# A change to a kernel

A Trainium2 kernel in Tile. Each change is traced through the code before it is run; then its result is given, and at the end why.

## The inputs

From the reference program:

~~~python
D_MODEL = 1024
BATCH = 1
SEQ = 1024
DEPTH = 2
CTX_LEN = 256
GRID_W = 64
ROPE_BASE = 10000.0
Q_BLOCK = 128
EPS = 1e-6
D_MIX = D_MODEL
SSD_WIDTH = D_MIX // 2
SSD_HEAD_DIM = 64
SSD_HEADS = SSD_WIDTH // SSD_HEAD_DIM
SSD_GROUPS = 2
SSD_STATE = 128
SSD_CHUNK = 128
CONV_K = 5
XBC_DIM = SSD_WIDTH + 2 * SSD_GROUPS * SSD_STATE
GQA_WIDTH = D_MIX // 4
GQA_HEAD_DIM = 64
GQA_HEADS = GQA_WIDTH // GQA_HEAD_DIM
GQA_KV_HEADS = GQA_HEADS // 2
DIFF_WIDTH = D_MIX // 4
DIFF_V_DIM = 64
DIFF_HEADS = DIFF_WIDTH // DIFF_V_DIM
DIFF_QK_DIM = DIFF_V_DIM // 2
IN_SPLITS = (
    ("xbc", XBC_DIM), ("z", SSD_WIDTH), ("dt", 2 * SSD_HEADS),
    ("gq", GQA_HEADS * GQA_HEAD_DIM), ("gk", GQA_KV_HEADS * GQA_HEAD_DIM),
    ("gv", GQA_KV_HEADS * GQA_HEAD_DIM), ("gg", GQA_WIDTH),
    ("dq", 2 * DIFF_HEADS * DIFF_QK_DIM), ("dk", 2 * DIFF_HEADS * DIFF_QK_DIM),
    ("dv", DIFF_HEADS * DIFF_V_DIM), ("dg", DIFF_WIDTH),
)
IN_COLS = sum(s for _, s in IN_SPLITS)
~~~

The reference program's inputs, by name, type and shape:

~~~text
x: float32 [1, 1024, 1024]
c: float32 [1, 1024]
ctx: float32 [1, 256, 1024]
c_ctx: float32 [1024]
w_mod: float32 [2, 1024, 3072]
b_mod: float32 [2, 3072]
g_pre: float32 [2, 1024]
g_post: float32 [2, 1024]
w_in: float32 [2, 1024, 3344]
conv_w: float32 [2, 5, 1024]
conv_b: float32 [2, 1024]
a_log_fwd: float32 [2, 8]
a_log_bwd: float32 [2, 8]
dt_bias_fwd: float32 [2, 8]
dt_bias_bwd: float32 [2, 8]
d_skip: float32 [2, 8]
ssd_norm_g: float32 [2, 512]
q_norm_g: float32 [2, 64]
k_norm_g: float32 [2, 64]
diff_lambda: float32 [2, 4, 32]
diff_norm_g: float32 [2, 64]
w_out: float32 [2, 1024, 1024]
~~~

## The kernel

This version passes the check below. Parts that the changes do not touch are left out, as marked.

~~~python
import math
from contextlib import ExitStack
import concourse.bass as bass
import concourse.tile as tile
from concourse import mybir
from concourse._compat import with_exitstack
F32 = mybir.dt.float32
F32R = mybir.dt.float32r
I32 = mybir.dt.int32
AF = mybir.ActivationFunctionType
ALU = mybir.AluOpType
AX = mybir.AxisListType
PSUM = bass.MemoryType.PSUM
DRAM = bass.MemoryType.DRAM
DEPTH = 2
P = 128
KT = 8
NT = 10
T = NT * P
EPS = 1e-6
DSCALE = 32 ** -0.5
PK = {}
# ... lines 23 to 28 left out
NPK = _o
NPM = PK["convw"][0]
TOUT = 1
LEAD = 24
WB, RB, T2B = 9, 3, 2
NSC, NTP, NPO, NXO = 2, 2, 2, 2
FOFF = 0
QB, PFB, PHB, LAG, PTB = 1, 2, 3, 3, 10
FILL = (1.0, 0.8)
@with_exitstack
def block_kernel(ctx: ExitStack, tc: tile.TileContext, tok, cvec, wmod, pack,
                 wtok, wdt, wT, wout, ropeg, roped, masks, out):
    nc = tc.nc
    V, S_, G, TE, SY = nc.vector, nc.scalar, nc.gpsimd, nc.tensor, nc.sync
    def pool(name, bufs=1, **kw):
        return tc.tile_pool(name=name, bufs=bufs, reuse_waits="tile", **kw)
    cp = ctx.enter_context(pool("const"))
    dp = ctx.enter_context(tc.tile_pool(name="scratch", bufs=1, space=DRAM))
    small = ctx.enter_context(pool("small", 2))
    cv = cp.tile([P, KT, 2], F32, name="cv")
    SY.dma_start(cv, cvec)
    ones = cp.tile([P, P], F32, name="ones")
    SY.dma_start(ones, masks[3])
    ident = cp.tile([P, P], F32, name="ident")
    SY.dma_start(ident, masks[0])
    pm = []
    for l in range(DEPTH):
        pm_ = cp.tile([P, NPM], F32, name=f"pm{l}")
        SY.dma_start(pm_, pack[l][:, 0:NPM])
        pm.append(pm_)
    mge = cp.tile([P, P], F32, name="mge")
    mle = cp.tile([P, P], F32, name="mle")
    ii = cp.tile([32, 16], F32, name="ii")
    fold = cp.tile([P, 64], F32, name="fold")
    def load_consts():
        SY.dma_start(ii, masks[4][0:32, 0:16])
        SY.dma_start(mge, masks[1])
        SY.dma_start(mle, masks[2])
        SY.dma_start(fold, masks[5][:, 0:64])
    def rsqrt(x, shape, tag, pl=None):
        pl = pl or small
        yi = pl.tile(shape, I32, name="nri", tag=f"nri{tag}")
        V.tensor_scalar(yi, x.bitcast(I32), 1, None, op0=ALU.logical_shift_right)
        yj = pl.tile(shape, I32, name="nrj", tag=f"nrj{tag}")
        V.tensor_scalar(yj, yi, -1.0, float(0x5F3759DF), op0=ALU.mult, op1=ALU.add)
        y = yj.bitcast(F32)
        t = pl.tile(shape, F32, name="nrt", tag=f"nrt{tag}")
        r = pl.tile(shape, F32, name="nrr", tag=f"nrr{tag}")
# ... lines 77 to 82 left out
    def lo_part(eng, out_, full, hi):
        eng.tensor_tensor(out_, full, hi.bitcast(F32), op=ALU.subtract)
    def cs(c):
        return slice(c * P, (c + 1) * P)
    cth = cp.tile([P, KT, 2], F32, name="cth")
    s2 = cp.tile([P, KT, 2], F32, name="s2")
# ... lines 89 to 91 left out
    mA = [cp.tile([P, KT, 2], F32, name=f"mA{l}") for l in range(DEPTH)]
    mB = [cp.tile([P, KT, 2], F32, name=f"mB{l}") for l in range(DEPTH)]
    mG = [cp.tile([P, KT, 2], F32, name=f"mG{l}") for l in range(DEPTH)]
    def modulation(l, part, mp, mpp, tag, step, wtag, wbufs, rtag):
        def pk_of(n):
            a, b = PK[n]
            return pm[l][:, a:b].unsqueeze(2).to_broadcast([P, KT, 2])
        rows = []
        for hf in range(2):
            ps = mpp.tile([2, 512], F32, name="mps", tag=tag)
            for k in range(KT):
                w = mp.tile([P, 512], F32, name="wm", tag=wtag, bufs=wbufs)
# ... lines 104 to 107 left out
            row = mp.tile([2, 512], F32, name="mrow", tag=rtag, bufs=2)
            V.tensor_copy(row, ps)
            rows.append(row)
        ps = mpp.tile([P, KT, 2], F32, name="mpt", tag=tag)
# ... lines 112 to 122 left out
    d_h = dp.tile([8, P, T], F32, name="h1")
    rnext = cp.tile([P, NT], F32, name="rnext")
    BLK = ((256, 512), (0, 256), (768, 512))
    def broadcast_row(pl, ps, r, n):
        dg = pl.tile([P, 512], F32, name="diag", tag="diag", bufs=1)
        for j in range(n):
            V.tensor_scalar(dg[:, cs(j)], ident, r[:, j:j + 1], None, op0=ALU.mult)
        TE.matmul(ps[:, :n * P], ones, dg[:, :n * P], start=True, stop=True)
    us = ExitStack()
    u = None
    def u_tile(l, k, c0, n, hr, x, eng):
        side = 1 if c0 == 0 else 0
        S_.activation(x[:, :n], hr[:, :n], AF.Identity, scale=mA[l][:, k, side:side + 1],
                      bias=mB[l][:, k, side:side + 1])
        uh = u[:, 0, k, c0:c0 + n]
        V.tensor_copy(uh, x[:, :n])
        lo_part(eng, u[:, 1, k, c0:c0 + n], x[:, :n], uh)
    def stats(acc, n, pp, tag, bufs=2):
        ps = pp.tile([P, 4], F32, name="stt", tag=tag, bufs=bufs)
        for j in range(n // P):
            for i in range(2):
                TE.matmul(ps[:, j:j + 1], acc[:, i, cs(j)], ones[:, 0:1], start=i == 0, stop=i == 1)
        ms = small.tile([P, 4], F32, name="oms")
        V.tensor_scalar(ms[:, :n // P], ps[:, :n // P], 1.0 / 1024, EPS, op0=ALU.mult, op1=ALU.add)
        return rsqrt(ms[:, :n // P], [P, n // P], f"o{n}")
    def spread(r, n, pp, tag, rtag, pl, bufs=2):
        ps = pp.tile([P, 512], F32, name="bps", tag=tag, bufs=bufs)
        broadcast_row(pl, ps, r, n // P)
        rb = pl.tile([P, 512], F32, name="rb", tag=rtag)
        S_.copy(rb[:, :n], ps[:, :n])
        return rb
    def square_sum(pl, acc, x, n, j):
        if j < 2:
            S_.activation(acc[:, j, :n], x[:, :n], AF.Square)
        else:
            sq = pl.tile([P, 512], F32, name="sq", tag="sq", bufs=2)
            S_.activation(sq[:, :n], x[:, :n], AF.Square)
            (V if j % 2 else G).tensor_tensor(acc[:, j % 2, :n], acc[:, j % 2, :n], sq[:, :n], op=ALU.add)
    u = us.enter_context(pool("u0", side="right")).tile([P, 2, KT, T], F32R, name="u")
    def start():
        hts, wms = {}, {}
        def load_tok(bi):
            c0, n = BLK[bi]
            m = 1024 // n
            for k in range(0, KT, m):
                if bi == 0:
                    ht = spA.tile([P, m, n], F32, name="ht", tag="ht", bufs=4)
                else:
                    ht = sp0.tile([P, m, n], F32, name="ht", tag="wm", bufs=12)
                SY.dma_start(ht, tok[:, k:k + m, c0:c0 + n])
                for i in range(m):
                    hts[(bi, k + i)] = ht[:, i]
        def load_mod(q):
            for part in (1, 0):
                w = sp0.tile([P, KT, P], F32, name="wm", tag="wm", bufs=12)
                SY.dma_start(w, wmod[0, :, :, part * 1024 + q * P:part * 1024 + q * P + P])
                wms[(q, part)] = w
        def normalise(bi):
            c0, n = BLK[bi]
            acc = sp0.tile([P, 2, 512], F32, name="acc", tag="acc", bufs=2)
            for k in range(KT):
                square_sum(sp0, acc, hts[(bi, k)], n, k)
            rb = spread(stats(acc, n, spp0, "stt", 1), n, spp0, "bps", "rb", sp0, 1)
            for k in range(KT):
                ht = hts[(bi, k)]
                (G if k % 4 == 3 else V).tensor_tensor(ht, ht, rb[:, :n], op=ALU.mult)
        def mod_tile(q):
            for part in (1, 0):
                w = wms[(q, part)]
                ps = spp0.tile([2, P], F32, name="mps", tag="mps")
                for k in range(KT):
                    TE.matmul(ps, s2[:, k, :], w[:, k], start=k == 0, stop=k == KT - 1)
                row = sp0.tile([2, P], F32, name="mrow", tag="mrow", bufs=2)
                S_.copy(row, ps)
                pt = spp0.tile([P, 2], F32, name="mpt", tag="mpt", bufs=1)
                TE.transpose(pt, row, ident[0:2, 0:2])
                def of(n):
                    return pm[0][:, PK[n][0] + q:PK[n][0] + q + 1].to_broadcast([P, 2])
# ... lines 201 to 204 left out
        def units(bi, ks):
            c0, n = BLK[bi]
            for k in ks:
                x = sp0.tile([P, 512], F32, name="x", tag="x", bufs=3)
                u_tile(0, k, c0, n, hts[(bi, k)], x, G if k % 2 else V)
# ... lines 210 to 229 left out
    def out_mm(ps, n, ys, wa, wb, k, first, end):
        TE.matmul(ps[:, :n], wa[:, k], ys[k][:, 0, :n], start=first, stop=False)
        TE.matmul(ps[:, :n], wa[:, k], ys[k][:, 1, :n], start=False, stop=False)
        TE.matmul(ps[:, :n], wb[:, k], ys[k][:, 0, :n], start=False, stop=end)
    def make_finish(l, y7, w7, d_op, hsrc):
        last = l == DEPTH - 1
        c2, n2 = BLK[2]
        def u_next(un, pw, bi, xs=None):
            c0, n = BLK[bi]
            rb = spread(rnext[:, c0 // P:(c0 + n) // P], n, pw, "xo", "rb", un)
            for k in range(KT):
                if xs is None:
                    ht = un.tile([P, 512], F32, name="ut", tag="ut", bufs=4)
                    SY.dma_start(ht[:, :n], d_h[k, :, c0:c0 + n])
                else:
                    ht = xs[k]
                (G if k % 4 == 3 else V).tensor_tensor(ht[:, :n], ht[:, :n], rb[:, :n], op=ALU.mult)
                u_tile(l + 1, k, c0, n, ht, ht, G if k % 2 else V)
                yield
        def end_block(un, pw):
            hs, xs = [], []
            for j in range(8):
                pt = un.tile([P, 512], F32, name="part", tag="part", bufs=2)
                SY.dma_start(pt, d_op[j][:, c2:c2 + n2])
                if j == 0:
                    acc = un.tile([P, 2, 512], F32, name="acc", tag="acc", bufs=1)
                ps = pw.tile([P, 512], F32, name="ops", tag="xe", bufs=4)
                out_mm(ps, n2, [y7], w7[0][:, j:j + 1], w7[1][:, j:j + 1], 0, True, True)
                o = un.tile([P, 512], F32, name="o", tag="o", bufs=8)
                V.tensor_tensor(o, ps, pt, op=ALU.add)
                square_sum(un, acc, o, n2, j)
                xs.append(o)
                yield
            rb = spread(stats(acc, n2, pw, "xo"), n2, pw, "xo", "rb", un)
            acc = un.tile([P, 2, 512], F32, name="acc", tag="acc", bufs=1)
            for j in range(8):
                h = un.tile([P, 512], F32, name="hl", tag="hl", bufs=8 if last else 3)
                SY.dma_start(h, hsrc(j, c2, n2))
                V.scalar_tensor_tensor(xs[j], xs[j], mG[l][:, j, 0:1], rb, op0=ALU.mult, op1=ALU.mult)
                (G if j % 4 == 3 else V).tensor_tensor(xs[j], xs[j], h, op=ALU.add)
                if last:
                    SY.dma_start(out[j, :, c2 - 256:c2 - 256 + n2], xs[j])
                else:
                    SY.dma_start(d_h[j, :, c2:c2 + n2], xs[j])
                    square_sum(un, acc, xs[j], n2, j)
                yield
            if not last:
                V.tensor_copy(rnext[:, c2 // P:(c2 + n2) // P], stats(acc, n2, pw, "xo"))
                for _ in u_next(un, pw, 2, xs):
                    yield
        def finish():
            with pool("ow", 2, space=PSUM) as pw, pool("tail", 2) as un:
                eb = end_block(un, pw)
                if last:
                    for _ in eb:
                        yield
                    return
                for _ in u_next(un, pw, 0):
                    next(eb)
                yield
                for _ in u_next(un, pw, 1):
                    next(eb)
                yield
                for _ in eb:
                    yield
        return finish
    lpool = ctx.enter_context(pool("layer"))
    tail = None
    for l in range(DEPTH):
        last = l == DEPTH - 1
        lam_init = 0.8 - 0.6 * math.exp(-0.3 * l)
        hsrc = (lambda j, c0, n: tok[:, j, c0:c0 + n]) if l == 0 else (lambda j, c0, n: d_h[j, :, c0:c0 + n])
        t0 = 2 if last else 0
        d_dq = dp.tile([P, NT, 2, 4, P], F32R, name=f"dq{l}")
        d_dk = dp.tile([P, NT, 2, 4, P], F32R, name=f"dk{l}")
        d_gq = dp.tile([P, NT, 2, 4, P], F32R, name=f"gq{l}")
        d_gk = dp.tile([2, P, T], F32R, name=f"gk{l}")
        d_v = dp.tile([NT, P, 768], F32R, name=f"v{l}")
        d_gt = dp.tile([NT, P, 512], F32, name=f"gt{l}")
        d_z = dp.tile([NT, P, 512], F32, name=f"z{l}")
        d_acs = dp.tile([2, NT, 8, P], F32, name=f"acs{l}")
        d_xb = dp.tile([NT, P, 2, 384], F32, name=f"xb{l}")
        d_bc = dp.tile([4, P, T], F32, name=f"bc{l}")
        d_yp = dp.tile([NT, P, 512], F32, name=f"yp{l}")
        d_y = dp.tile([8, P, T], F32, name=f"y{l}")
        d_op = dp.tile([8, P, T], F32, name=f"op{l}")
        d_o = dp.tile([8, P, T], F32, name=f"o{l}")
        def lt_(shape, name):
            return lpool.tile(shape, F32, name=f"{name}{l}")
        pk = lt_([P, NPK - NPM], "pk")
        def pc(n):
            a, b = PK[n]
            return pk[:, a - NPM:b - NPM]
        hw = lt_([P, 48], "hw")
        SY.dma_start(pk, pack[l][:, NPM:NPK])
        V.tensor_scalar(hw, pk[:, 0:48], 0.5, None, op0=ALU.mult)
        aneg = lt_([P, 16], "aneg")
        S_.activation(aneg, pc("alog"), AF.Exp)
        V.tensor_scalar(aneg, aneg, -1.0, None, op0=ALU.mult)
        gdn = lt_([P, 64], "gdn")
        V.tensor_scalar(gdn, pc("dg"), 0.5 * (1.0 - lam_init), None, op0=ALU.mult)
        nlam = lt_([P, 1], "nlam")
        lt = small.tile([P, 2, 32], F32, name="lt")
        lv = pc("lam").rearrange("p (a b d) -> p a b d", a=2, b=2)
        V.tensor_mul(lt, lv[:, :, 0, :], lv[:, :, 1, :])
        le = small.tile([P, 2], F32, name="le")
        V.tensor_reduce(le, lt, axis=AX.X, op=ALU.add)
        S_.activation(le, le, AF.Exp)
        V.tensor_sub(nlam, le[:, 1:2], le[:, 0:1])
        V.tensor_scalar(nlam, nlam, -lam_init, None, op0=ALU.add)
        if l:
            u = us.enter_context(pool("u1", side="right")).tile([P, 2, KT, T], F32R, name="u")
            pj_ = ExitStack()
            prj = pj_.enter_context(pool("prj1", 2, space=PSUM))
        NC1 = 4 if l else 3
        wts = ExitStack()
        wp = wts.enter_context(pool(f"wT{l}", 2 * NC1, side="right")) if l else wp0
        conv_raw = ExitStack()
        rw = conv_raw.enter_context(pool("convr", NC1, side="right"))
        def dt_part(tp):
            wd = tp.tile([P, KT, 16], F32, name="wd")
            SY.dma_start(wd, wdt[l])
            whl = tp.tile([P, KT, 32], F32R, name="whl")
            S_.copy(whl[:, :, 0:16], wd)
            lo_part(V, whl[:, :, 16:32], wd, whl[:, :, 0:16])
            dT = tp.tile([32, T], F32, name="dT")
            for c0, w_ in BLK:
                ps = prj.tile([P, 512], F32, name="prj", tag="prj")
                for k in range(KT):
                    for a in range(2):
                        TE.matmul(ps[:32, :w_], whl[:, k, :], u[:, a, k, c0:c0 + w_],
                                  start=k == 0 and a == 0, stop=k == KT - 1 and a == 1)
                S_.copy(dT[:, c0:c0 + w_], ps[:32, :w_])
            pt = xpp.tile([P, NT, 2, 8], F32, name="pt", tag="gp")
            for t in range(NT):
                TE.matmul(pt[:, t].rearrange("p a h -> p (a h)"), dT[:, cs(t)], ii, start=True, stop=True)
            sh = [P, 2, NT, 8]
            x_ = tp.tile(sh, F32, name="dx")
            V.tensor_tensor(x_, pt.rearrange("p t a h -> p a t h"),
                            pc("dtb").rearrange("p (a h) -> p a h", a=2).unsqueeze(2).to_broadcast(sh), op=ALU.add)
            e_ = tp.tile(sh, F32, name="de")
            S_.activation(e_, x_, AF.Abs)
            S_.activation(e_, e_, AF.Exp, scale=-1.0)
            d_ = tp.tile(sh, F32, name="dd")
            V.tensor_scalar(d_, e_, 2.0, None, op0=ALU.add)
            V.reciprocal(d_, d_)
            V.tensor_mul(e_, e_, d_)
            q_ = tp.tile(sh, F32, name="dq")
# ... lines 378 to 384 left out
            dA = tp.tile(sh, F32, name="dA")
# ... lines 386 to 388 left out
            pa = xpp.tile([P, 2, 80], F32, name="pa", tag="pd")
            TE.matmul(pa[:, 0, :], mge, dAf[:, 0, :], start=True, stop=True)
            TE.matmul(pa[:, 1, :], mle, dAf[:, 1, :], start=True, stop=True)
            pq = xpp.tile([P, 2, NT, 8], F32, name="pq", tag="po")
# ... lines 393 to 400 left out
            px = xpp.tile([P, 2, P], F32, name="px", tag="st")
            accf = acs.rearrange("p a t h -> p a (t h)")
            aT = tp.tile([80, 2, P], F32, name="aT")
# ... lines 404 to 407 left out
        def t_weights(wp, i):
            wh, wl = [], []
            for hk in range(2):
                wf = wp.tile([P, 4, P], F32, name="wTf", tag="wTf", bufs=2)
                SY.dma_start(wf, wT[l, i, :, hk * 4:hk * 4 + 4, :])
                a = wp.tile([P, 4, P], F32R, name="wTh", tag="wTh")
                b = wp.tile([P, 4, P], F32R, name="wTl", tag="wTl")
                S_.copy(a, wf)
                lo_part(G, b, wf, a)
                wh.append(a)
                wl.append(b)
            return wh, wl
        def has_ctx(i):
            return not (last and i % 4 == 1)
        raws = {}
        def t_block(i, bi, w):
# ... lines 424 to 426 left out
            ps = prj.tile([P, 512], F32, name="prj", tag="prj")
# ... lines 428 to 437 left out
            if i not in raws:
                raws[i] = rw.tile([P, 1288], F32, name="craw", tag="craw")
                for z0, z1 in ((0, 2), (258, 262), (1286, 1288)):
                    G.memset(raws[i][:, z0:z1], 0.0)
            raw = raws[i]
            if n == 256:
                S_.copy(raw[:, 2:258], ps[:, 0:256])
                V.tensor_add(raw[:, 2:258], ps[:, 256:512], raw[:, 2:258])
            else:
                S_.copy(raw[:, c0 + 6:c0 + 518], ps)
        def conv_tile(vp, i):
            raw = raws.pop(i)
            acc = vp.tile([P, 1288], F32, name="cacc", tag="cacc")
            a0 = 0 if has_ctx(i) else 260
            S_.activation(acc[:, a0:1284], raw[:, a0:1284], AF.Identity,
                          bias=hw[:, 40 + i:41 + i], scale=hw[:, i * 5:i * 5 + 1])
            for j in range(1, 5):
                V.scalar_tensor_tensor(
                    acc[:, a0:1284], raw[:, a0 + j:1284 + j], hw[:, i * 5 + j:i * 5 + j + 1],
                    acc[:, a0:1284], op0=ALU.mult, op1=ALU.add)
            S_.activation(raw[:, a0:1284], acc[:, a0:1284], AF.Tanh)
            V.scalar_tensor_tensor(acc[:, a0:1284], raw[:, a0:1284], 1.0, acc[:, a0:1284],
                                   op0=ALU.add, op1=ALU.mult)
            g, j = i // 4, i % 4
# ... lines 462 to 465 left out
            if j != 1:
                xt = vp.tile([P, NT, P], F32, name="xt", tag="xt")
                for c0, m in ((0, 2), (2, 4), (6, 4)):
                    pt = trp.tile([P, 4, P], F32, name="xtp", tag="tr")
# ... lines 470 to 494 left out
        dts = sp1.tile([P, 2, NT, 8], F32, name="dts")
        acs = sp1.tile([P, 2, NT, 8], F32, name="acs")
        eacs = sp1.tile([P, 2, NT, 8], F32, name="eacs")
        etot = sp1.tile([P, 2, NT, 8], F32, name="etot")
        coef = sp1.tile([P, 2, NT, 8], F32, name="coef")
# ... lines 500 to 517 left out
        Sf = sp.tile([P, 2, 256], F32, name="Sf")
        Sb = sp.tile([P, 2, 256], F32, name="Sb")
        def heads(x):
            return x.rearrange("p (h d) -> p h d", h=8)
        def per_head(tab_, dr, c):
            return tab_[:, dr, c, :].unsqueeze(2).to_broadcast([P, 8, 64])
        def state_step(c, dr, xb, S, first):
            xs = sp.tile([P, 2, 256], F32, name="xs", tag="xs")
# ... lines 526 to 529 left out
            ps = xpp.tile([P, 2, 256], F32, name="stp", tag="st")
# ... lines 531 to 538 left out
        def y_off(c, dr, bc, S):
            po = xpp.tile([P, 2, 256], F32, name="po", tag="po")
            for g in range(2):
                TE.matmul(po[:, g], bc[g], S[:, g], start=True, stop=True)
            yt = sp.tile([P, 512], F32, name="yt", tag="yt")
            V.tensor_tensor(heads(yt), heads(po.rearrange("p g x -> p (g x)")), per_head(eacs, dr, c), op=ALU.mult)
            return yt
        def finish(c, y):
            zt = sp.tile([P, 512], F32, name="zt", tag="zt")
            SY.dma_start(zt, d_z[c])
            G.tensor_tensor(y, y, zt, op=ALU.mult)
            sa = small.tile([P, 1], F32, name="sa")
# ... lines 551 to 554 left out
            pt = trp.tile([P, 4, P], F32, name="ytp", tag="tr")
# ... lines 556 to 560 left out
        def scan():
            half = set()
            for c, cb in enumerate((1, 0, 9, 8, 7, 6, 5, 4, 3, 2)):
                xb = sp.tile([P, 2, 384], F32, name="xbf", tag="xb", bufs=2)
                SY.dma_start(xb, d_xb[c])
                if c >= t0:
                    ab = sp.tile([P, 2, 8, P], F32, name="ab", tag="ab")
                    SY.dma_start(ab, d_acs[:, c].unsqueeze(0).to_broadcast([P, 2, 8, P]))
                    bc = sp.tile([P, 4, P], F32, name="bct", tag="bct", bufs=2)
                    SY.dma_start(bc, d_bc[:, :, cs(c)].rearrange("i p t -> p i t"))
                    pg = xpp.tile([P, 2, P], F32, name="gp", tag="gp")
                    for g in range(2):
                        TE.matmul(pg[:, g], bc[:, 2 * g], bc[:, 2 * g + 1], start=True, stop=True)
                    gf = sp.tile([P, 2, 2, P], F32, name="gf", tag="gf")
                    V.tensor_tensor(gf[:, 0], pg, mge.unsqueeze(1).to_broadcast([P, 2, P]), op=ALU.mult)
                    V.tensor_tensor(gf[:, 1], pg, mle.unsqueeze(1).to_broadcast([P, 2, P]), op=ALU.mult)
                    D, W = ab[:, 0], ab[:, 1]
# ... lines 578 to 588 left out
                    y = sp.tile([P, 512], F32, name="y", tag="y", bufs=2)
# ... lines 590 to 593 left out
                    pd = xpp.tile([P, 8, 64], F32, name="pd", tag="pd")
# ... lines 595 to 601 left out
                    if c in half:
                        yt = sp.tile([P, 512], F32, name="yp", tag="yp")
# ... lines 604 to 613 left out
                xb = sp.tile([P, 2, 384], F32, name="xbb", tag="xb", bufs=2)
                SY.dma_start(xb, d_xb[cb])
                if c and cb >= t0:
                    ct = sp.tile([P, 2, P], F32, name="ct", tag="ct")
                    SY.dma_start(ct, d_bc.rearrange("(g b) p t -> b p g t", b=2)[1][:, :, cs(cb)])
                    yt = y_off(cb, 1, (ct[:, 0], ct[:, 1]), Sb)
                    if cb in half:
                        y = sp.tile([P, 512], F32, name="y", tag="y", bufs=2)
# ... lines 622 to 630 left out
        def qk_split(ck, r, nh, d, nq=0):
            st = ck.tile([P, nh, 2, d], F32R, name="st", tag="st", bufs=2)
            r3 = r.rearrange("p (h d) -> p h d", h=nh)
            if nq:
                S_.activation(st[:, 0:nq, 0, :], r3[:, 0:nq], AF.Copy, scale=DSCALE)
                V.scalar_tensor_tensor(st[:, 0:nq, 1, :], r3[:, 0:nq], DSCALE,
                                       st[:, 0:nq, 0, :].bitcast(F32), op0=ALU.mult, op1=ALU.subtract)
            if nq < nh:
                S_.copy(st[:, nq:, 0, :], r3[:, nq:])
                lo_part(G, st[:, nq:, 1, :], r3[:, nq:], st[:, nq:, 0, :])
            return st.rearrange("p h a d -> p (h a d)").bitcast(F32)
        def qk_transpose(ck, sf, b0, nb):
            ps = trp.tile([P, 4, P], F32, name="qps", tag="tr")
            for i in range(nb):
                TE.transpose(ps[:, i, :], sf[:, (b0 + i) * P:(b0 + i + 1) * P], ident)
            tt = ck.tile([P, 4, P], F32R, name="tt", tag="tt", bufs=2)
            S_.copy(tt[:, :nb], ps[:, :nb])
            return tt.bitcast(F32)
        def store_t(dst, src):
            SY.dma_start(dst.rearrange("m p t -> p m t").bitcast(F32), src)
        def store_twice(dst, src):
            r = src.shape[0]
            SY.dma_start(dst.rearrange("(c r) m t -> r c (m t)", c=2).bitcast(F32),
                         src.rearrange("r m t -> r (m t)").unsqueeze(1).to_broadcast([r, 2, 4 * P]))
        def dq_out(ck, sf, b0, t):
            tt = qk_transpose(ck, sf, b0, 4)
            for mp_ in range(2):
                for a in range(2):
                    r0 = mp_ * 64 + a * 32
                    store_twice(d_dq[a * 64:a * 64 + 64, t, mp_], tt[r0:r0 + 32])
        def dk_out(ck, sf, b0, t):
            tt = qk_transpose(ck, sf, b0, 4)
            for mp_ in range(2):
                store_twice(d_dk[:, t, mp_], tt[mp_ * 64:mp_ * 64 + 64])
        def gq_out(ck, sf, t):
            tt = qk_transpose(ck, sf, 0, 4)
            for a in range(2):
                store_twice(d_gq[:, t, a], tt[a * 64:a * 64 + 64])
        def rope(ck, raw, nh, hd, ctab, s_lo, s_hi, full):
            s4 = raw.rearrange("p (h a d) -> p h a d", h=nh, a=2)
            t2 = ck.tile([P, nh, 2, hd], F32, name="t2", tag="t2", bufs=T2B)
            V.tensor_tensor(t2[:, :, 0, :], s4[:, :, 1, :], s_lo.unsqueeze(1).to_broadcast([P, nh, hd]),
                            op=ALU.mult)
            V.tensor_tensor(t2[:, :, 1, :], s4[:, :, 0, :], s_hi.unsqueeze(1).to_broadcast([P, nh, hd]),
                            op=ALU.mult)
            if full:
                V.tensor_tensor(s4, s4, ctab.unsqueeze(1).to_broadcast([P, nh, 2, hd]), op=ALU.mult)
            else:
                s3 = s4.rearrange("p h a d -> p (h a) d")
                V.tensor_tensor(s3, s3, ctab.unsqueeze(1).to_broadcast([P, nh * 2, hd]), op=ALU.mult)
            G.tensor_tensor(raw, raw, t2.rearrange("p h a d -> p (h a d)"), op=ALU.add)
        def gqa_norm(ck, raw, parts, t):
            nh = raw.shape[1] // 64
            raw3 = raw.rearrange("p (h d) -> p h d", h=nh)
            sq = ck.tile([P, nh, 64], F32, name="gsq", tag="t2", bufs=T2B)
            S_.activation(sq, raw3, AF.Square)
            ss = small.tile([P, nh], F32, name="gss", tag=f"gss{nh}")
            V.tensor_reduce(ss, sq, axis=AX.X, op=ALU.add)
            V.tensor_scalar(ss, ss, 1.0 / 64, EPS, op0=ALU.mult, op1=ALU.add)
            rr = rsqrt(ss, [P, nh], f"g{nh}")
            V.tensor_tensor(raw3, raw3, rr.unsqueeze(2).to_broadcast([P, nh, 64]), op=ALU.mult)
            for gname, h0, n in parts:
                if t < 2:
                    V.tensor_tensor(raw3[:, h0:h0 + n], raw3[:, h0:h0 + n],
                                    gain[gname].unsqueeze(1).to_broadcast([P, n, 64]), op=ALU.mult)
                else:
                    c_, s_ = tab[gname]
                    rope(ck, raw[:, h0 * 64:h0 * 64 + n * 64], n, 32, c_[:, t - 2], s_[:, t - 2, 0],
                         s_[:, t - 2, 1], True)
        with pool("rot") as rp, pool("tokc", 2) as ck:
            rd = rp.tile([P, 3, 8, 16], F32, name="rd")
            cosd, sind, nsind = rd[:, 0], rd[:, 1], rd[:, 2]
            cosg = ck.tile([P, 8, 32], F32, name="cosg", tag="st", bufs=2)
            sing = ck.tile([P, 8, 32], F32, name="sing", tag="st", bufs=2)
            SY.dma_start(rd, roped.rearrange("a p t c -> p a t c"))
            SY.dma_start(cosg, ropeg[0])
            SY.dma_start(sing, ropeg[1])
            gain = {}
            for n, sc in (("qg", 64 ** -0.5), ("kg", 1.0)):
                gn = rp.tile([P, 64], F32, name=f"gn{n}")
                V.tensor_scalar(gn, pc(n), sc, None, op0=ALU.mult)
                gain[n] = gn
            tab = {}
            for n in ("kg", "qg"):
                c_ = rp.tile([P, 8, 2, 32], F32, name=f"C{n}")
                s_ = rp.tile([P, 8, 2, 32], F32, name=f"S{n}")
                for hf in range(2):
                    ga = gain[n][:, hf * 32:hf * 32 + 32].unsqueeze(1).to_broadcast([P, 8, 32])
                    gb = gain[n][:, 32 - hf * 32:64 - hf * 32].unsqueeze(1).to_broadcast([P, 8, 32])
                    G.tensor_tensor(c_[:, :, hf, :], cosg, ga, op=ALU.mult)
                    V.scalar_tensor_tensor(s_[:, :, hf, :], sing, -1.0 if hf == 0 else 1.0, gb,
                                           op0=ALU.mult, op1=ALU.mult)
                tab[n] = (c_, s_)
            CW = (512, 512, 512, 256, 512)
            CO = (0, 512, 1024, 1536, 1792)
            def tok_chunk(ck, ch, first):
                w_ = CW[ch]
                wh, wl = [], []
                for k in range(KT):
                    wf = wk.tile([P, 512], F32, name="wf", tag="wf", bufs=3)[:, 0:w_]
                    SY.dma_start(wf, wtok[l, :, k, CO[ch]:CO[ch] + w_])
                    a = wk.tile([P, 512], F32R, name="wh", tag="wh", bufs=WB)[:, 0:w_]
                    b = wk.tile([P, 512], F32R, name="wl", tag="wl", bufs=WB)[:, 0:w_]
                    S_.copy(a, wf)
                    lo_part(G if k % 2 else V, b, wf, a)
                    wh.append(a)
                    wl.append(b)
                for t in range(first, NT):
                    konly = last and ch in (1, 2) and t < 2
                    c0 = 256 if konly else 0
                    ps = prj.tile([P, 512], F32, name="prj", tag="prj")[:, 0:w_]
                    for k in range(KT):
                        uh = u[:, 0, k, cs(t)]
                        ul = u[:, 1, k, cs(t)]
                        TE.matmul(ps[:, c0:], uh, wh[k][:, c0:], start=k == 0, stop=False)
                        TE.matmul(ps[:, c0:], uh, wl[k][:, c0:], start=False, stop=False)
                        TE.matmul(ps[:, c0:], ul, wh[k][:, c0:], start=False, stop=k == KT - 1)
                    if ch in (0, 4):
                        raw = ck.tile([P, 512], F32, name="th", tag="t2" if ch == 0 else "th", bufs=T2B)
                        S_.activation(raw, ps, AF.Tanh, scale=0.5)
                        V.scalar_tensor_tensor(raw, raw, 1.0, ps, op0=ALU.add, op1=ALU.mult)
                        SY.dma_start((d_gt if ch else d_z)[t], raw)
                        yield
                        continue
                    if ch == 3:
                        vs = ck.tile([P, 4, 2, 64], F32R, name="vs", tag="st", bufs=2)
                        v3 = ps.rearrange("p (h d) -> p h d", h=4)
                        S_.copy(vs[:, :, 0, :], v3)
                        lo_part(V, vs[:, :, 1, :], v3, vs[:, :, 0, :])
                        SY.dma_start(d_v[t, :, 256:768].bitcast(F32), vs.rearrange("p h a d -> p (h a d)").bitcast(F32))
                        yield
                        continue
                    raw = ck.tile([P, 512], F32, name="raw", tag="raw", bufs=RB)
                    S_.copy(raw[:, c0:], ps[:, c0:])
                    if ch == 1:
                        if t >= 2:
                            rope(ck, raw, 16, 16, cosd[:, t - 2], nsind[:, t - 2], sind[:, t - 2], False)
                        if konly:
                            dk_out(ck, qk_split(ck, raw[:, 256:512], 8, 32), 0, t)
                        else:
                            sf = qk_split(ck, raw, 16, 32, 8)
                            dq_out(ck, sf, 0, t)
                            dk_out(ck, sf, 4, t)
                    else:
                        vs = ck.tile([P, 2, 2, 64], F32R, name="vs", tag="vs", bufs=2)
                        v3 = raw[:, 384:512].rearrange("p (h d) -> p h d", h=2)
                        S_.copy(vs[:, :, 0, :], v3)
                        lo_part(G, vs[:, :, 1, :], v3, vs[:, :, 0, :])
                        SY.dma_start(d_v[t, :, 0:256].bitcast(F32), vs.rearrange("p h a d -> p (h a d)").bitcast(F32))
                        if konly:
                            gqa_norm(ck, raw[:, 256:384], (("kg", 0, 2),), t)
                            sf, b0 = qk_split(ck, raw[:, 256:384], 2, 64), 0
                        else:
                            gqa_norm(ck, raw[:, 0:384], (("qg", 0, 4), ("kg", 4, 2)), t)
                            sf, b0 = qk_split(ck, raw[:, 0:384], 6, 64), 4
                            gq_out(ck, sf, t)
                        store_t(d_gk[:, :, cs(t)], qk_transpose(ck, sf, b0, 2)[:, 0:2])
                    yield
            sc = scan()
            for ch in (0, 1, 2, 3):
                for _ in tok_chunk(ck, ch, t0 if ch == 0 else 0):
                    next(sc, None)
            for _ in sc:
                pass
        ps_.close()
        ls = ExitStack()
        o7 = ls.enter_context(pool(f"end{l}"))
        ats = ExitStack()
        apl = ats.enter_context(pool("attl", 2))
        stk, vt = {}, {}
        QR = ((t0, 6), (6, NT))
        def load_v(i, tag, bufs):
            v = apl.tile([P, NT, P], F32R, name="vt", tag=tag, bufs=bufs)
            G.dma_start(v, d_v[:, :, i * P:(i + 1) * P].rearrange("t p c -> p t c"))
            return v
        def load_head(kind, m, ph):
            a, b = QR[ph]
            qt = apl.tile([P, 6, 2, P], F32R, name="q", tag=f"q{kind}", bufs=QB)
            if kind == 0:
                if m % 2 == 0:
                    stk["gk"] = apl.tile([P, NT, P], F32R, name="gk", tag="gk", bufs=1)
                    G.dma_start(stk["gk"], d_gk[m // 2].rearrange("p (t c) -> p t c", c=P))
                G.dma_start(qt[:, 0:b - a], d_gq[:, a:b, :, m, :])
                stk[(0, m, ph)] = [(stk["gk"], [qt[:, :, 0], qt[:, :, 1]])]
                if m % 2 == 0:
                    vt[(m // 2, ph, 0)] = load_v(m // 2, "gv", 1)
            else:
                kt = apl.tile([P, NT, 2, P], F32R, name="dk", tag="dk", bufs=1)
                G.dma_start(kt, d_dk[:, :, :, m, :])
                G.dma_start(qt[:, 0:b - a], d_dq[:, a:b, :, m, :])
                stk[(1, m, ph)] = [(kt[:, :, i], [qt[:, :, i]]) for i in range(2)]
                vt[(m, ph)] = load_v(2 + m, "dv", 2)
        class Job:
            pass
        def make_job(kind, m, tq, nq):
            jb = Job()
            jb.kind, jb.m, jb.tq, jb.nq = kind, m, tq, nq
            jb.ph = 1 if tq == 6 else 0
            jb.q0 = tq - QR[jb.ph][0]
            jb.nk = NT if tq >= 2 else 2
            n = 2 if kind else 1
            jb.s2 = small.tile([P, 4, n], F32, name="s2", tag=f"s2{kind}", bufs=4)
            jb.pt = [None] * nq
            jb.pairs = [((j, 0), (j, 1)) for j in range(nq)] if kind else \
                [((j, 0), (j + 1, 0)) for j in range(0, nq, 2)]
            return jb
        order = []
        for h in range(4):
            for kind in (0, 1):
                for tq, nq in ((0, 2), (2, 4)):
                    if tq or not last:
                        order.append((kind, h, tq, nq))
        nA = len(order)
        order += [(kind, h, 6, 4) for kind, h in ((0, 0), (1, 0), (0, 1), (1, 1), (0, 2), (0, 3), (1, 2), (1, 3))]
        jobs = [make_job(*o) for o in order]
        heads_ = [(jb.kind, jb.m, jb.ph) for jb in jobs]
        def prefetch(n):
            for kind in (0, 1):
                for k in range(n, len(jobs)):
                    if jobs[k].kind == kind:
                        if heads_[k] not in stk:
                            load_head(*heads_[k])
                        break
        with pool("gates", 2) as ck:
            prefetch(0)
            for n_, _ in enumerate(tok_chunk(ck, 4, t0)):
                pass
        tks.close()
        us.close()
        pj_.close()
        os_ = ExitStack()
        op = os_.enter_context(pool(f"out{l}"))
        def split_y(dst, src, n):
            S_.copy(dst[:, 0, :n], src[:, :n])
            lo_part(V, dst[:, 1, :n], src[:, :n], dst[:, 0, :n])
        def load_w(wp, j, k0, nk):
            wf = wp.tile([P, 4, P], F32, name="wof", tag="wof", bufs=2)
            SY.dma_start(wf[:, :nk], wout[l, j, :, k0:k0 + nk, :])
            wa = wp.tile([P, 4, P], F32R, name="woh", tag="woh", bufs=2)
            wb = wp.tile([P, 4, P], F32R, name="wol", tag="wol", bufs=2)
            S_.copy(wa[:, :nk], wf[:, :nk])
            lo_part(G, wb[:, :nk], wf[:, :nk], wa[:, :nk])
            return wa, wb
        def out_part(bi, k0, nk, pp, tag):
            c0, n = BLK[bi]
            side = 1 if c0 == 0 else 0
            end = k0 + nk == 8
            ys = []
            for k in range(nk):
                y2 = op.tile([P, 2, 512], F32R, name="y2", tag="y2", bufs=4)
                yf = op.tile([P, 512], F32, name="yf", tag="yf", bufs=2)
                SY.dma_start(yf[:, :n], d_y[k0 + k][:, c0:c0 + n])
                V.tensor_copy(y2[:, 0, :n], yf[:, :n])
                lo_part(G, y2[:, 1, :n], yf[:, :n], y2[:, 0, :n])
                ys.append(y2)
            yield
            acc = op.tile([P, 2, 512], F32, name="acc", tag="acc") if end else None
            for j in range(8):
                wa, wb = load_w(op, j, k0, nk)
                if k0:
                    pt = op.tile([P, 512], F32, name="part", tag="part", bufs=2)
                    SY.dma_start(pt[:, :n], d_op[j][:, c0:c0 + n])
                ps = pp.tile([P, 512], F32, name="ops", tag=tag)
                for k in range(nk):
                    out_mm(ps, n, ys, wa, wb, k, k == 0, k == nk - 1)
                    if k == 1:
                        yield
                o = op.tile([P, 512], F32, name="o", tag="o", bufs=2)
                if k0:
                    V.tensor_tensor(o[:, :n], ps[:, :n], pt[:, :n], op=ALU.add)
                else:
                    S_.copy(o[:, :n], ps[:, :n])
                SY.dma_start((d_o if end else d_op)[j][:, c0:c0 + n], o[:, :n])
                if end:
                    square_sum(op, acc, o, n, j)
                yield
            if not end:
                return
            rb = spread(stats(acc, n, pp, tag), n, pp, tag, "rb", op)
            yield
            acc = op.tile([P, 2, 512], F32, name="acc", tag="acc")
            for j in range(8):
                o = op.tile([P, 512], F32, name="ol", tag="part", bufs=2)
                SY.dma_start(o[:, :n], d_o[j][:, c0:c0 + n])
                h = op.tile([P, 512], F32, name="hl", tag="hl", bufs=2)
                SY.dma_start(h[:, :n], hsrc(j, c0, n))
                V.scalar_tensor_tensor(o[:, :n], o[:, :n], mG[l][:, j, side:side + 1], rb[:, :n],
                                       op0=ALU.mult, op1=ALU.mult)
                V.tensor_tensor(o[:, :n], o[:, :n], h[:, :n], op=ALU.add)
                if last:
                    SY.dma_start(out[j, :, c0 - 256:c0 - 256 + n], o[:, :n])
                else:
                    SY.dma_start(d_h[j, :, c0:c0 + n], o[:, :n])
                    square_sum(op, acc, o, n, j)
                if j % 2:
                    yield
# ... lines 927 to 929 left out
        y7 = o7.tile([P, 2, 512], F32R, name="y7")
        w7 = [o7.tile([P, 8, P], F32R, name=f"w7{i}") for i in range(2)]
        def load_w7():
            for j in (0, 4):
                wf = op.tile([P, 4, P], F32, name="w7f", tag="wof", bufs=2)
                SY.dma_start(wf, wout[l, j:j + 4, :, 7, :].rearrange("j p c -> p j c"))
                S_.copy(w7[0][:, j:j + 4], wf)
                lo_part(V, w7[1][:, j:j + 4], wf, w7[0][:, j:j + 4])
        with pool("att", 2) as ap, pool("attX", NXO, space=PSUM) as aX, pool("attO", NPO, space=PSUM) as aO, \
                pool("attS", 1, space=PSUM) as aS, pool("attT", NTP, space=PSUM) as aT_:
            def s_row(jb, j, mp_):
                full = jb.nk == NT
                kt, qq = stk[(jb.kind, jb.m, jb.ph)][mp_]
                cols = ((0, 512), (512, 1024), (1024, T)) if full else ((0, 256),)
                t_ = ap.tile([P, T], F32, name="pt", tag="pt", bufs=PTB)
                mt = small.tile([P, 3], F32, name="mt", bufs=6)
                for i, (a, b) in enumerate(cols):
                    ps = aS.tile([P, 512], F32, name="sc", tag="sc", bufs=NSC)
                    for x, q in enumerate(qq):
                        TE.matmul(ps[:, 0:b - a].rearrange("p (t c) -> p t c", c=P), q[:, jb.q0 + j], kt[:, a // P:b // P],
                                  start=x == 0, stop=x == len(qq) - 1)
# ... lines 951 to 953 left out
                if full:
                    nm = small.tile([P, 1], F32, name="nm", bufs=6)
# ... lines 956 to 959 left out
            def s_pair(jb, pair):
# ... lines 961 to 966 left out
                if jb.kind == 1:
                    j = pair[0][0]
                    c = small.tile([P, 2], F32, name="cc", bufs=3)
# ... lines 970 to 974 left out
            def y_out(kind, pair, blk, yk):
                tq, nq = blk
                w_ = nq * P
                tp = aX.tile([P, 512], F32, name="yp", tag="xo")
                for j in range(nq):
                    TE.transpose(tp[:, j * P:(j + 1) * P], yk[:, j], ident)
                if kind == 1 and pair == 1 and tq == 6:
                    split_y(y7, tp, w_)
                    return
                ys = ap.tile([P, 512], F32, name="ys", tag="ys", bufs=1)
                S_.copy(ys[:, :w_], tp[:, :w_])
                SY.dma_start(d_y[4 + 2 * kind + pair][:, tq * P:tq * P + w_], ys[:, :w_])
            def out_a(jb):
                nq = jb.nq
                jb.ot = ap.tile([P, 512], F32, name="ot", tag="ot")
                S_.copy(jb.ot[:, :nq * P], jb.po[:, :nq * P])
                jb.ri = small.tile([P, 4], F32, name="ri", bufs=3)
                V.reciprocal(jb.ri[:, :nq], jb.s2[:, :nq, 0])
                jb.gg = ap.tile([P, 4, 64], F32, name="gg", tag="gg")
                SY.dma_start(jb.gg[:, :nq], d_gt[jb.tq:jb.tq + nq, :, jb.kind * 256 + jb.m * 64:jb.kind * 256 + jb.m * 64 + 64]
                             .rearrange("t p c -> p t c"))
            def out_b(jb):
                nq, kind, m = jb.nq, jb.kind, jb.m
                blk = (jb.tq, nq)
                pr = aX.tile([P, 4, 64], F32, name="pr", tag="xo")
                for j in range(nq):
                    TE.matmul(pr[:, j, :], jb.ot[:, cs(j)], fold, start=True, stop=True)
                oo = ap.tile([P, 4, 64], F32, name="oo", tag="oo", bufs=1)
                rib = jb.ri[:, :nq].unsqueeze(2).to_broadcast([P, nq, 64])
                hf = m % 2
                if hf == 0:
                    yks[(kind, blk)] = ap.tile([P, nq, P], F32, name="yk", tag=f"yk{nq}", bufs=3)
# ... lines 1007 to 1010 left out
                else:
                    V.tensor_tensor(oo[:, :nq], pr[:, :nq], rib, op=ALU.mult)
                    sq = ap.tile([P, 4, 64], F32, name="osq", tag="osq", bufs=1)
                    G.tensor_tensor(sq[:, :nq], oo[:, :nq], oo[:, :nq], op=ALU.mult)
                    ss = small.tile([P, 4], F32, name="dss")
# ... lines 1016 to 1026 left out
            def w_front(jb, s):
                w_ = jb.nq * P
                tp = aT_.tile([P, 512], F32, name="tp", tag="tp")
                for j in range(jb.nq):
                    TE.transpose(tp[:, j * P:(j + 1) * P], jb.pt[j][:, cs(s)], ident)
                pf = ap.tile([P, 512], F32, name="pf", tag="pf", bufs=PFB)
                ph = ap.tile([P, 512], F32R, name="ph", tag="ph", bufs=PHB)
                pl = ap.tile([P, 512], F32R, name="pl", tag="pl", bufs=PHB)
                S_.copy(pf[:, :w_], tp[:, :w_])
                V.tensor_copy(ph[:, :w_], pf[:, :w_])
                lo_part(G, pl[:, :w_], pf[:, :w_], ph[:, :w_])
                return (jb, s, w_, ph, pl)
            def w_back(args):
                jb, s, w_, ph, pl = args
                if s == 0:
                    jb.po = aO.tile([P, 512], F32, name="po", tag="po")
                vv = vt[(jb.m // 2, jb.ph, 0) if jb.kind == 0 else (jb.m, jb.ph)][:, s]
                TE.matmul(jb.po[:, :w_], vv, ph[:, :w_], start=s == 0, stop=False)
                TE.matmul(jb.po[:, :w_], vv, pl[:, :w_], start=False, stop=s == jb.nk - 1)
                if s == jb.nk - 1:
                    out_a(jb)
                    later.append((step_no[0] + 1, lambda: out_b(jb)))
            def run_later(everything=False):
                for it in [x for x in later if everything or x[0] <= step_no[0]]:
                    later.remove(it)
                    it[1]()
            squeue = [(n, p) for n, jb in enumerate(jobs) for p in jb.pairs]
            scost = [(1.0 if jobs[n].nk == NT else 0.25) * (1.6 if jobs[n].kind else 1.0) for n, p in squeue]
            stotal = sum(scost)
# ... lines 1056 to 1058 left out
            def s_next():
                n, p = squeue[sdone[0]]
                sdone[1] += scost[sdone[0]]
                sdone[0] += 1
                s_pair(jobs[n], p)
                live[0] += 1 if jobs[n].kind else 2
                if sdone[0] == len(squeue) or squeue[sdone[0]][0] != n:
                    prefetch(n + 1)
            fills = []
            fcount = [0.0]
            def fill(rate):
                fcount[0] += rate
                while fcount[0] >= 1.0 and fills:
                    fcount[0] -= 1.0
                    with tc.high_priority(-FOFF):
                        if next(fills[0], "end") == "end":
                            fills.pop(0)
# ... lines 1076 to 1081 left out
            wback = []
            for n, jb in enumerate(jobs):
                while sdone[0] < len(squeue) and squeue[sdone[0]][0] <= n:
                    s_next()
# ... lines 1086 to 1114 left out
    for _ in tail[0]():
        pass
    tail[1].close()
def lay_out(inputs):
    import numpy as np
    f = {k: np.asarray(v) for k, v in inputs.items()}
    L = DEPTH
# ... lines 1122 to 1153 left out
    def angles(dim):
        q = dim // 4
        inv = (np.float32(10000.0) ** (-np.arange(q, dtype=np.float32) / np.float32(q))).astype(np.float32)
        a = np.concatenate([r_[:, None] * inv, c_[:, None] * inv], axis=-1).astype(np.float32)
        a = a.reshape(8, P, 2 * q).transpose(1, 0, 2)
        return np.cos(a).astype(np.float32), np.sin(a).astype(np.float32)
# ... lines 1160 to 1175 left out
def kernel(**inputs):
# ... lines 1177 to 1183 left out
    for name, a in lay_out(inputs).items():
        arrays[f"in_{name}_dram"] = a
        args[name] = nc.dram_tensor(f"in_{name}_dram", a.shape, _mybir.dt.from_np(a.dtype),
                                    kind="ExternalInput").ap()
    args["out"] = nc.dram_tensor("out_0_dram", (8, P, 1024), F32, kind="ExternalOutput").ap()
# ... lines 1189 to 1193 left out
~~~

## The check

Each version is built for the chip and then run in the instruction-level simulator with its race detector on. The run must end, and the outputs must be finite and agree with the reference within bounds. A version can fail by a data race, a semaphore race, a deadlock, NaN or inf, wrong values, a read of memory that it has not written, or a refusal by the build. The simulator fills memory that was never written with NaN and refuses most reads of bytes that still belong to an earlier tile. Tile gives a tile its slot at its first write; tiles of one tag take their slots in the order in which the code first writes them, while other ready work may be reordered; a deadlock over slots is found when the kernel is built. The race detector takes semaphore waits and drains, with what follows from them, as order. Queue order serves between TensorE's matmuls and transposes, except in the row-tile case below; on another engine it does not order a compute instruction's write after an earlier compute instruction's read, whatever the distance. It also counts as data races, when nothing orders them, two engines on one PSUM bank and 32-partition quadrant, reads included; two matmuls from different row tiles of one tiling mode into one bank and quadrant; and two Pool instructions in which different Q7 cores both read or both write the same 16 partitions, the cores being counted from each operand's start partition. A wait on an engine's compute instruction covers its earlier compute instructions. Most reads of SBUF or PSUM bytes last written under another tensor's name are refused, padding included.

## Change 1, to the kernel above

~~~diff
--- before.py
+++ after.py
@@ -746,7 +746,7 @@
                         TE.matmul(ps[:, c0:], uh, wl[k][:, c0:], start=False, stop=False)
                         TE.matmul(ps[:, c0:], ul, wh[k][:, c0:], start=False, stop=k == KT - 1)
                     if ch in (0, 4):
-                        raw = ck.tile([P, 512], F32, name="th", tag="t2" if ch == 0 else "th", bufs=T2B)
+                        raw = ck.tile([P, 512], F32, name="th", tag="t2", bufs=T2B)
                         S_.activation(raw, ps, AF.Tanh, scale=0.5)
                         V.scalar_tensor_tensor(raw, raw, 1.0, ps, op0=ALU.add, op1=ALU.mult)
                         SY.dma_start((d_gt if ch else d_z)[t], raw)
@@ -787,8 +787,8 @@
                         store_t(d_gk[:, :, cs(t)], qk_transpose(ck, sf, b0, 2)[:, 0:2])
                     yield
             sc = scan()
-            for ch in (0, 1, 2, 3):
-                for _ in tok_chunk(ck, ch, t0 if ch == 0 else 0):
+            for ch in (0, 1, 4, 2):
+                for _ in tok_chunk(ck, ch, t0 if ch in (0, 4) else 0):
                     next(sc, None)
             for _ in sc:
                 pass
@@ -853,7 +853,7 @@
                         break
         with pool("gates", 2) as ck:
             prefetch(0)
-            for n_, _ in enumerate(tok_chunk(ck, 4, t0)):
+            for _ in tok_chunk(ck, 3, 0):
                 pass
         tks.close()
         us.close()
~~~

### Trace

1. The diff, hunk by hunk.
 - Hunk 1: the `th` tile of chunks 0 and 4 now always takes tag `t2`; shape [P, 512] F32, bufs T2B = 2.
 - Hunk 2: the chunks run beside `scan()` become 0, 1, 4, 2, with `first` = t0 for 0 and 4. Chunk 4 writes `d_gt`; chunk 3, which writes `d_v[t, :, 256:768]`, leaves this loop.
 - Hunk 3: inside the `gates` pool, after `prefetch(0)`, `tok_chunk(ck, 3, 0)` replaces `tok_chunk(ck, 4, t0)`.

2. Hunk 1: does the tile fit the shared tag? `t2` also holds the rope scratch (chunk 1: 16 × 2 × 16 = 512 floats) and `gsq` (6 × 64 = 384 floats). The new user is 512 floats, 2 KiB, so the slot size stays 2 KiB. With two slots, chunk 4 at t=0 takes one, t=1 the other, and t=2 waits for the store of t=0 to `d_gt`. That store depends only on ACT, then V, then the DMA of its own tile. Nothing in it waits for a later `t2` tile, so no slot cycle forms.

3. Hunk 2: do the step counts matter? Layer 0 has t0 = 0: 10+10+10+10 = 40 yields, against 10+10+10+10 = 40 before. Layer 1 has t0 = 2: 8+10+8+10 = 36, against 8+10+10+10 = 38. Each yield does `next(sc, None)`, and whatever remains is drained by `for _ in sc: pass`. The scan is therefore completed in either layer. Parts of `scan` are left out, but its draining is printed.

4. Chunk 4 in its new place: `CW[4]` = 512 and `CO[4]` = 1792, and both are indexed by `ch`, so the position in the loop does not shift columns. `konly` needs ch in (1, 2), so it is False and c0 = 0. The target `(d_gt if ch else d_z)[t]` picks `d_gt` for ch = 4. The readers are in `out_a`, after both pools, so bytes of t0..9 are written earlier under that name.

5. Chunk 3 in the `gates` pool: it takes `vs`, tag `st`, bufs 2, shape 4 × 2 × 64 = 512 floats, 2 KiB each. The pool formerly held `th` with two slots of 2 KiB, so its size is unchanged. The chunk needs `prj` and `wk`; `prj` is used there by the former chunk 4 as well, and `pj_.close()` and `tks.close()` stand after the loop. `S_.copy` and `lo_part(V, ...)` read PSUM on ACT and V, which may read it. No Pool instruction touches PSUM: G splits only SBUF weights.

6. Who writes what `prefetch(0)` reads? In layer 0, jobs[0] is (0, 0, 0, 2) and the first kind-1 job is (1, 0, 0, 2), at index 2. `prefetch(0)` loops over both kinds and calls `load_head(0, 0, 0)` and `load_head(1, 0, 0)`.
 - Kind 0: `d_gk[0]` and `d_gq` come from chunk 2, done. `load_v(0, "gv", 1)` reads `d_v[:, :, 0:128]`, and chunk 2 wrote `d_v[t, :, 0:256]` for t = 0..9. These are covered.
 - Kind 1: `d_dk` and `d_dq` come from chunk 1, done. Then `vt[(m, ph)] = load_v(2 + m, "dv", 2)` with m = 0 gives i = 2, reading `d_v[:, :, 256:384]` for all ten t.

7. Is 256:384 written before that? The only printed writer is chunk 3, `SY.dma_start(d_v[t, :, 256:768]...)`. It is now issued after `prefetch(0)` in code order: trip t = 0 writes columns 256..767 of row 0, trip 9 those of row 9, all after the load. Could dependency tracking move the load behind the writes? It tracks accesses in traced order, so load then store is a write after a read: the store waits for the load, the opposite of what is needed. `d_v` is `dp.tile(..., name=f"v{l}")`, a new tensor per layer, so layer 0 has no earlier content. The load reads 10 × 128 × 128 never-written elements.

8. Could a later load mend it? `if heads_[k] not in stk` keeps (1, 0, 0) from being loaded again. `w_back` takes `vt[(jb.m, jb.ph)][:, s]` as the stationary operand, so the unwritten values would enter `jb.po`. Heads m = 1..3 and phase 1 load from `prefetch(n + 1)`, after chunk 3, and are sound.

9. In layer 1 the first kind-1 head is again m = 0, ph 0 (tq = 2), and `d_v1` meets the same order. It comes later than layer 0.

10. Weighing: tags, space, yields and the moved gate chunk close. The load of `d_v[:, :, 256:384]` ahead of its only writer is certain on every schedule, because the recorded edge fixes that order. It is not a race, since the pair is ordered, only the wrong way. NaN would follow from the fill, yet the first event is the read of unwritten DRAM. The forecast is a read of memory never written, with NaN as the nearest alternative label.

Verdict before the run: it reads memory that it has not written, or goes out of bounds (chance of passing: 2 in 100).

### Result

The version produced NaN or inf.

~~~text
NonfiniteError: v0_689 has 163840 nan elements, 100%
~~~

## Trying a fix

Step 7 found this fault: `v0` is `d_v` of layer 0, and 163840 = 10 × 128 × 128 is the whole load of columns 256:384, hence 100% NaN. A repair must trace `prefetch(0)` after chunk 3's stores; moving that call keeps the new chunk order.

~~~diff
--- before.py
+++ after.py
@@ -853,7 +853,7 @@
                         break
         with pool("gates", 2) as ck:
-            prefetch(0)
             for _ in tok_chunk(ck, 3, 0):
                 pass
+            prefetch(0)
         tks.close()
         us.close()
~~~

All ten stores of `d_v[t, :, 256:768]` now precede `load_v(2, "dv", 2)` in traced order, so the load waits for them, in layer 1 too. `apl` is already open and stays open, and chunk 3 uses none of its tiles, so slots and space totals stay the same. `jobs` and `stk` are first consumed later, in the attention part. What remains is a fault in left-out lines or a reordering that exposes a race, both unlikely. Chance of passing: 92 in 100.

The patched version passed the check.

The run confirms that the patch cures the fault; it was not run on a chip. It keeps the chunk order and the shared tag. It gives up tracing the six early loads ahead of chunk 3, though only the `dv` load needs that chunk's stores; how the other five were scheduled is not shown. So "must trace `prefetch(0)`" asks for more than the fault does: only that one load has to be traced after the stores it reads. The forecast's "first consumed later" is false: `heads_` reads `jobs` before the `gates` pool, and `prefetch` reads both. No other printed place needs mending.

## Why change 1 failed

The deciding rule is Tile's: dependencies follow traced order, so a load traced before its store makes the store wait. In the passing kernel the loop `for ch in (0, 1, 2, 3)` stood before `prefetch(0)`; that placement was the protection.

A chip would be harmed: in the first phase (`ph` = 0), head 0 of the second kind would multiply by whatever the scratch DRAM held, probably finite and with no error. Not run.

The trace in hindsight. The forecast was right about the cause, and step 7 decided it. Step 8 rightly shows that no later load mends it.

Step 10 is false in its forecast label, "a read of memory never written". The first event was indeed that read, but the check reported what the read returned, as `NonfiniteError`, so the nearest alternative label was the result. The other counts hold: 40 yields in layer 0, 36 against 38 in layer 1, 2 KiB for `th` and `vs`, job index 2 for the first kind-1 job. The patched version keeps the shared `t2` tag and the moved gate chunk and passes, which supports steps 2 to 4. Step 3 left the body of `scan` unseen but rested on its printed draining.

To carry over. When a producer loop is moved past a prefetch, list every DRAM column range that the prefetch reads for each kind and find its writer earlier in code order; Tile orders a load traced before its store as load first.
